# Two-layer transformer with four sequence mixers and a gated feed-forward network

A Trainium2 kernel in Tile, and a series of changes to it. Each change is traced through the code, then its result is given.

The kernel keeps activations feature-major in eight tiles of 128 partitions by 640 tokens and runs two layers, each with four mixers, a gated merge of their outputs and a feed-forward part. Most matmul weights arrive by DMA through `wraw`, `load_w` splits them into a high and a low part, and `gemm_fm` accumulates three products per tile in PSUM and leaves out the low-by-low term. ScalarE does most copies and the table functions, VectorE most of the remaining elementwise work, and GpSimd a few fills and masks in SBUF. Most temporaries come from pools with one shared tag each, chiefly `s` (12 slots), `d` (8), `q` (12) and the PSUM pools `pg` (2) and `pm` (4). The scheduler derives all semaphores from the tile accesses and hands a freed slot to the next first write of its tag.

## The inputs

The reference program's inputs, by name, type and shape:

~~~text
x_prompt: float32 [1, 128, 1024]
x_sample: float32 [1, 512, 1024]
c: float32 [1, 1024]
state_gdn: float32 [1, 2, 2, 4, 128, 128]
cache_diff_k: float32 [1, 2, 4, 256, 128]
cache_diff_v: float32 [1, 2, 4, 256, 128]
state_hgrn: float32 [1, 2, 2, 4, 128, 128]
cache_na_k: float32 [1, 2, 8, 256, 64]
cache_na_v: float32 [1, 2, 8, 256, 64]
c_ctx: float32 [1024]
w_ada: float32 [2, 1024, 6144]
b_ada: float32 [2, 6144]
norm1_g: float32 [2, 1024]
w_in: float32 [2, 1024, 11792]
gdn_conv_w: float32 [2, 1536, 5]
gdn_A_log: float32 [2, 2, 4]
gdn_dt_bias: float32 [2, 2, 4]
gdn_norm_g: float32 [2, 128]
diff_lambda: float32 [2, 4, 64]
diff_norm_g: float32 [2, 128]
hgrn_lb_logits: float32 [2, 2, 512]
hgrn_norm_g: float32 [2, 128]
na_rpb: float32 [2, 8, 15, 31]
w_branch: float32 [2, 4, 512, 1024]
w_out: float32 [2, 1024, 1024]
norm2_g: float32 [2, 1024]
w_ffn_gate: float32 [2, 1024, 2816]
w_ffn_up: float32 [2, 1024, 2816]
w_ffn_down: float32 [2, 2816, 1024]
final_norm_g: float32 [1024]
~~~

## The kernel

This version passes the check below. Parts that the changes do not touch are left out, as marked.

~~~python
import math
from contextlib import ExitStack
import numpy as np
import concourse.bass as bass
import concourse.tile as tile
from concourse import mybir
F32 = mybir.dt.float32
F32R = mybir.dt.float32r
I32 = mybir.dt.int32
ACT = mybir.ActivationFunctionType
ALU = mybir.AluOpType
AX = mybir.AxisListType
PSUM = bass.MemoryType.PSUM
DRAM = bass.MemoryType.DRAM
L, D, TP, TL, T = 2, 1024, 128, 512, 640
HT = T // 2
PAST, DFF, NFF = 256, 2816, 22
EPS = 1e-6
NEG = -1e30
WIN = ((0, 23), (8, 31), (24, 31), (40, 24))
BOFF = (0, 184, 184, 432)
NBIAS = 624
LAM0 = [0.8 - 0.6 * math.exp(-0.3 * l) for l in range(L)]
def sk(ap, off, *dims):
    return bass.AP(tensor=ap.tensor, offset=ap.offset + off, ap=[list(ap.ap[0])] + [list(d) for d in dims])
def bc(ap, n):
    return bass.AP(tensor=ap.tensor, offset=ap.offset, ap=[list(d) for d in ap.ap] + [[0, n]])
def bc1(ap, n):
    d = [list(x) for x in ap.ap]
    return bass.AP(tensor=ap.tensor, offset=ap.offset, ap=[d[0], [0, n]] + d[1:])
class Net:
    def __init__(self, tc, I, O, depth=L, dbg=False):
        self.tc, self.nc, self.I, self.O, self.depth, self.dbg = tc, tc.nc, I, O, depth, dbg
        nc = tc.nc
        self.mm, self.tp = nc.tensor.matmul, nc.tensor.transpose
        self.v, self.a, self.g = nc.vector, nc.scalar, nc.gpsimd
    def S(self, name, w=T, dt=F32):
        t = self.s.tile([128, 648], dt, tag="s", name=name)
        return t[:, :w]
    def Q(self, name, w=128, dt=F32):
        t = self.q.tile([128, 128], dt, tag="q", name=name)
        return t[:, :w]
    def Dt(self, name, dt=F32):
        return self.d.tile([128, 2, T], dt, tag="d", name=name)
    def M(self, name):
        return self.pm.tile([128, 512], F32, tag="m", name=name)
    def G2(self, name):
        return self.pg.tile([128, 2, 512], F32, tag="g", name=name)
    def sm(self, name, n, dt=F32):
        return self.small.tile([128, n], dt, tag=f"{name}", name=name)
    def load_w(self, src, n=1024):
        raw = self.wraw.tile([128, 1024], F32, tag="raw", name="raw")
        self.nc.sync.dma_start(raw[:, :n], src)
        hi = self.whl.tile([128, 1024], F32R, tag="hi", name="whi")
        lo = self.whl.tile([128, 1024], F32R, tag="lo", name="wlo")
        self.a.copy(hi[:, :n], raw[:, :n])
        self.v.tensor_tensor(lo[:, :n], raw[:, :n], hi[:, :n].bitcast(F32), ALU.subtract)
        return hi, lo
    def gemm_fm(self, w, xs, kts, ps, M=128, woff=0, start=True, stop=True):
        mm = self.mm
        hi, lo = w
        nk = len(kts)
        for i, kt in enumerate(kts):
            xh, xl = xs[kt]
            a, b = hi[:, woff + i * M:woff + (i + 1) * M], lo[:, woff + i * M:woff + (i + 1) * M]
            for j in range(2):
                mm(ps[:M, j, :HT], a, xh[:, j * HT:(j + 1) * HT], start=start and i == 0, stop=False)
            for j in range(2):
                mm(ps[:M, j, :HT], a, xl[:, j * HT:(j + 1) * HT], start=False, stop=False)
            for j in range(2):
                mm(ps[:M, j, :HT], b, xh[:, j * HT:(j + 1) * HT], start=False, stop=stop and i == nk - 1)
    def proj(self, l, m):
        w = self.load_w(self.I['win'][l, m])
        ps = self.G2("pin")
        self.gemm_fm(w, self.h, range(8), ps)
        return ps
    def proj_tok(self, l, i):
# ... lines 78 to 80 left out
        for t in range(5):
            p = pa if t < 4 else pb
            o = p.rearrange("p a (b c) -> p (a b) c", b=2)[:, t % 4, :]
            for k in range(8):
                hi, lo = ws[k // 4]
                c = slice((k % 4) * 256, (k % 4) * 256 + 256)
                xh, xl = self.h[k]
                ts = slice(t * 128, t * 128 + 128)
                self.mm(o, xh[:, ts], hi[:, c], start=k == 0, stop=False)
                self.mm(o, xh[:, ts], lo[:, c], start=False, stop=False)
                self.mm(o, xl[:, ts], hi[:, c], start=False, stop=k == 7)
        return pa.rearrange("p a (b c) -> p (a b) c", b=2), pb.rearrange("p a (b c) -> p (a b) c", b=2)
    def split(self, src, hi, lo):
        self.a.copy(hi, src)
        self.v.tensor_tensor(lo, src, hi.bitcast(F32), ALU.subtract)
    def rsqrt(self, x, n, name):
        v = self.v
        y = self.sm(f"{name}_y", n)
        t = self.sm(f"{name}_t", n)
        i = self.sm(f"{name}_i", n, I32)
        v.tensor_scalar(i, x.bitcast(I32), 1, None, ALU.logical_shift_right)
        v.tensor_scalar(y.bitcast(I32), i, -1, 0x5F3759DF, ALU.mult, ALU.add)
        for _ in range(4):
            v.scalar_tensor_tensor(t, y, -0.5, y, ALU.mult, ALU.mult)
            v.tensor_tensor(t, t, x, ALU.mult)
            v.scalar_tensor_tensor(y, t, 1.5, y, ALU.add, ALU.mult)
        return y
    @staticmethod
    def two(ap):
        return ap.rearrange("p (a b) -> p a b", a=2)
    def rstd_rows(self, xs):
        v, a = self.v, self.a
        acc = None
        for k in range(8):
            sq = self.S("sq")
            a.square(sq, xs[k])
            if acc is None:
                acc = sq
            else:
                v.tensor_tensor(acc, acc, sq, ALU.add)
        ps = self.M("pss")
# ... lines 122 to 133 left out
    def norm_mod(self, xs, gain, shift):
# ... lines 135 to 137 left out
        for k in range(8):
# ... lines 139 to 143 left out
            hi = self.hp.tile([128, T], F32R, tag="hh", name="hh")
            lo = self.hp.tile([128, T], F32R, tag="hl", name="hl")
            self.split(h, hi, lo)
            self.h.append((hi, lo))
    def silu_c(self):
        cs = []
        for g in range(2):
            c = self.Dt("cond").rearrange("p a b -> p (a b)")[:, :D]
            self.nc.sync.dma_start(c, self.I['cond'][g])
            th = self.Dt("condt").rearrange("p a b -> p (a b)")[:, :D]
            self.a.activation(th, c, ACT.Tanh, scale=0.5)
            self.v.scalar_tensor_tensor(c, th, 1.0, c, ALU.add, ALU.mult)
            cs.append(c)
        return cs
    def ada(self, l, cs, ms, mod):
        for m in ms:
            raw = self.wraw.tile([128, 1024], F32, tag="raw", name="raw")
            self.nc.sync.dma_start(raw, self.I['wada'][l, m])
            for g in range(2):
                junk = self.Dt("junk").rearrange("p a b -> p (a b)")[:, :D]
                self.v.tensor_tensor_reduce(junk, raw, cs[g], 0.5, 0.0, ALU.mult, ALU.add, mod[:, m, g:g + 1])
        a0, a1 = ms[0], ms[-1] + 1
        self.v.tensor_tensor(mod[:, a0:a1, :], mod[:, a0:a1, :], bc(self.bada[:, l, a0:a1], 2), ALU.add)
    def put_oT(self, oT, kt, ps, cols, scale, view=None):
        hi, lo = oT[kt][:, 0, cols] if view is None else view(oT[kt], 0), oT[kt][:, 1, cols] if view is None else view(oT[kt], 1)
        if scale is None:
            self.a.copy(hi, ps)
            self.v.tensor_tensor(lo, ps, hi.bitcast(F32), ALU.subtract)
        else:
            self.a.activation(hi, ps, ACT.Copy, scale=scale)
            self.v.scalar_tensor_tensor(lo, ps, scale, hi.bitcast(F32), ALU.mult, ALU.subtract)
    def gate_tok(self, l, i):
        pa, pb = self.proj_tok(l, i)
        z = self.Dt("z").rearrange("p a b -> p (a b)").rearrange("p (b c) -> p b c", c=256)
        th = self.Dt("zt").rearrange("p a b -> p (a b)").rearrange("p (b c) -> p b c", c=256)
        for p, o in ((pa[:, :4], slice(0, 4)), (pb[:, 0:1], slice(4, 5))):
            self.a.activation(th[:, o], p, ACT.Tanh, scale=0.5)
            self.v.scalar_tensor_tensor(z[:, o], th[:, o], 1.0, p, ALU.add, ALU.mult)
        return z
    def gated_norm_out(self, o, z, hc, eps, oT, kt, gvec):
        v, a = self.v, self.a
        ss = self.sm("gss", 5)
        sq = self.Q("gsq")
        for t in range(5):
            a.activation(sq, o[:, t * 128:(t + 1) * 128], ACT.Square, accum_out=ss[:, t:t + 1])
        ms = self.sm("gms", 5)
        v.tensor_scalar(ms, ss, 4.0 / 128, 4 * eps, ALU.mult, ALU.add)
        r = self.rsqrt(ms, 5, "grs")
        for t in range(5):
            c = slice(t * 128, (t + 1) * 128)
            v.scalar_tensor_tensor(o[:, c], o[:, c], r[:, t:t + 1], z[:, t, hc * 128:(hc + 1) * 128], ALU.mult, ALU.mult)
        ps, p2 = self.M("goT"), self.M("goT2")
        for t in range(5):
            self.tp(ps[:, t * 128:(t + 1) * 128] if t < 4 else p2[:, :128], o[:, t * 128:(t + 1) * 128], self.ident)
        self.put_oT(oT, kt, ps, slice(0, 512), gvec)
        self.put_oT(oT, kt, p2[:, :128], slice(512, 640), gvec)
    def a_small(self, l):
        v, a, I = self.v, self.a, self.I
        raw = self.wraw.tile([128, 1024], F32, tag="raw", name="raw")
        self.nc.sync.dma_start(raw[:, :128], I['wab'][l])
        w = self.sm("wabh", 128, F32R), self.sm("wabl", 128, F32R)
        self.split(raw[:, :128], *w)
        ps = self.G2("pab")
        self.gemm_fm(w, self.h, range(8), ps, M=16)
        ab = self.S("ab")
        a.copy(self.two(ab[:16]), ps[:16, :, :HT])
        pt = self.M("pabt")
        for t in range(5):
            self.tp(pt[:, t * 16:(t + 1) * 16], ab[:16, t * 128:(t + 1) * 128], self.ident[:16, :16])
        abt = self.sm("abt", 80)
        v.tensor_copy(abt, pt[:, :80])
        abv = abt.rearrange("p (t c) -> p t c", t=5)
        f = lambda n: self.sm(n, 40)
        u, e, w1, r, d = f("a_u"), f("a_e"), f("a_w"), f("a_r"), f("a_d")
        q = lambda t: t.rearrange("p (t c) -> p t c", t=5)
        v.tensor_tensor(q(u), abv[:, :, 0:8], bc1(self.dtb[:, l, :], 5), ALU.add)
        a.activation(e, u, ACT.Abs)
        a.activation(e, e, ACT.Exp, scale=-1.0)
        v.tensor_scalar(w1, e, 1.0, None, ALU.add)
        a.activation(r, w1, ACT.Ln)
        v.tensor_scalar(d, w1, -1.0, 1e-30, ALU.add, ALU.max)
        v.reciprocal(d, d)
        v.tensor_tensor(r, r, e, ALU.mult)
        v.tensor_tensor(r, r, d, ALU.mult)
        v.scalar_tensor_tensor(u, u, 0.0, r, ALU.max, ALU.add)
        g = f("a_g")
        gv = g.rearrange("p (d t h) -> p t d h", d=2, t=5)
        ea = self.sm("a_ea", 8)
        a.activation(ea, self.alog[:, l, :], ACT.Exp)
        v.tensor_scalar(ea, ea, -1.0, None, ALU.mult)
        for dr in range(2):
            v.tensor_tensor(gv[:, :, dr], q(u)[:, :, dr * 4:dr * 4 + 4], bc1(ea[:, dr * 4:dr * 4 + 4], 5), ALU.mult)
        be = f("a_b")
        bv = be.rearrange("p (d t h) -> p t d h", d=2, t=5)
        for dr in range(2):
            a.activation(bv[:, :, dr], abv[:, :, 8 + dr * 4:12 + dr * 4], ACT.Tanh, scale=0.5)
        v.tensor_scalar(be, be, 0.5, 0.5, ALU.mult, ALU.add)
        pe = self.M("peg")
        for i, (m, dr) in enumerate(((self.Ui, 0), (self.Ls, 0), (self.ones, 0), (self.Li, 1), (self.Us, 1), (self.ones, 1))):
            self.mm(pe[:, i * 20:(i + 1) * 20], m, g[:, dr * 20:(dr + 1) * 20], start=True, stop=True)
        eg = self.sm("a_eg", 120)
        a.activation(eg, pe[:, :120], ACT.Exp)
        ng = self.sm("a_ng", 120)
        v.tensor_scalar(ng, eg, -1.0, None, ALU.mult)
        self.g_, self.be, self.eg, self.ng = g, be, eg, ng
    def col(self, t, ty, tile_, h):
        i = ty * 20 + tile_ * 4 + h
        return t[:, i:i + 1]
    def conv_silu(self, l, ch, ps):
        v, a = self.v, self.a
        raw = self.S("craw", 646)
        for c in ((0, 2), (130, 132), (644, 646)):
            self.g.memset(raw[:, c[0]:c[1]], 0.0)
        a.copy(raw[:, 2:130], ps[:, 0, 0:128])
        a.copy(raw[:, 132:324], ps[:, 0, 128:320])
        a.copy(raw[:, 324:644], ps[:, 1, 0:320])
        c = self.S("cacc", 642)
        w = self.convw
        v.tensor_scalar(c, raw[:, 0:642], w[:, ch, 0:1], None, ALU.mult)
        for j in range(1, 5):
            v.scalar_tensor_tensor(c, raw[:, j:j + 642], w[:, ch, j:j + 1], c, ALU.mult, ALU.add)
        th = self.S("cth", 642)
        a.activation(th, c, ACT.Tanh, scale=0.5)
        v.scalar_tensor_tensor(c, th, 1.0, c, ALU.add, ALU.mult)
        return c
    def a_head(self, l, h):
# ... lines 270 to 273 left out
        for i in range(3):
            c = self.conv_silu(l, i * 4 + h, self.proj(l, i * 4 + h))
            ps, p2 = self.M("pat"), self.M("pat2")
            for t in range(5):
                o = 0 if t == 0 else 130 + (t - 1) * 128
                self.tp(ps[:, (t - 1) * 128:t * 128] if t else p2[:, :128], c[:, o:o + 128], self.ident)
            tk = self.S("atok")
            if i < 2:
                for t in range(5):
                    src = ps[:, (t - 1) * 128:t * 128] if t else p2[:, :128]
                    a.activation(sq, src, ACT.Square, accum_out=ss[:, i * 5 + t:i * 5 + t + 1])
                ms = self.sm("ams", 5)
# ... lines 286 to 292 left out
                for t in range(5):
                    self.tp(ps[:, (t - 1) * 128:t * 128] if t else p2[:, :128], tk[:, t * 128:t * 128 + 128], self.ident)
                f = self.S("afm")
                a.copy(f[:, 128:], ps)
                v.tensor_copy(f[:, :128], p2[:, :128])
                toks.append((tk, f))
            else:
                a.mul(tk[:, 128:], ps, 0.5)
                v.tensor_scalar(tk[:, :128], p2[:, :128], 0.5, None, ALU.mult)
# ... lines 302 to 304 left out
    def a_batch(self, sysm):
        v, a = self.v, self.a
        f4 = lambda t: t.rearrange("p (t c) -> p t c", t=4)
        t0, h0 = sysm[0][:2]
        if sysm[1][0] != t0:
            pick = lambda t, ty: t[:, ty * 20:(ty + 1) * 20].rearrange("p (t h) -> p t h", h=4)[:, t0:t0 + 4, h0]
        else:
            pick = lambda t, ty: t[:, ty * 20:(ty + 1) * 20].rearrange("p (t h) -> p t h", h=4)[:, t0, :]
        gf, gb = self.S("gmf", 512), self.S("gmb", 512)
        v.tensor_tensor(f4(gf), bc1(self.Ui, 4), bc(pick(self.g_, 0), 128), ALU.mult)
# ... lines 315 to 318 left out
        E = self.S("E", 512)
# ... lines 320 to 325 left out
        bm, bl = self.S("bm", 512), self.S("bl", 512)
        self.g.tensor_tensor(f4(bm), bc1(self.Us, 4), bc(pick(self.be, 0), 128), ALU.mult)
        self.g.tensor_tensor(f4(bl), bc1(self.Ls, 4), bc(pick(self.be, 1), 128), ALU.mult)
        self.g.tensor_tensor(bm, bm, bl, ALU.add)
        B = self.S("B", 512)
        v.tensor_tensor(B, pk, E, ALU.mult)
        v.tensor_tensor(B, B, bm, ALU.mult)
        AU, AL = self.S("AU", 512), self.S("AL", 512)
# ... lines 334 to 336 left out
        GX = self.Dt("GX").rearrange("p a b -> p (a b)")
        GT = self.Dt("GT").rearrange("p a b -> p (a b)")
        def vw(t, m, off=0, n=512):
            return sk(t, off, [2 * m, n // (2 * m)], [512 + m, 2], [1, m])
        def co(t, m):
            return sk(t, m, [2 * m, 512 // (2 * m)], [512 - m, 2], [1, m])
        def nat(t, m):
            return t.rearrange("p (n h i) -> p n h i", h=2, i=m)
        C = self.S("C", 512)
# ... lines 346 to 355 left out
        for lv in range(1, 7):
            m = 1 << lv
            C = self.S("C", 512)
# ... lines 359 to 363 left out
            W = self.S("W", 512)
# ... lines 365 to 369 left out
            if lv < 6:
                pt = self.M("pT")
                R = self.S("R", 512)
# ... lines 373 to 380 left out
    def a_latent(self, l, h, qf, kf, kt, vt, o):
        v, a = self.v, self.a
        AU, AL, GX = self.a_batch([(t, h, qf[:, t * 128:t * 128 + 128], kf[:, t * 128:t * 128 + 128]) for t in range(1, 5)])
        vn = [None, None]
        SS = self.Dt("SS")
        for dr in range(2):
            vn[dr] = self.S("vn", 512)
            order = (1, 2, 3, 4) if dr == 0 else (4, 3, 2, 1)
            st = lambda t: SS[:, dr, (t - 1) * 128:t * 128]
            self.nc.sync.dma_start(st(order[0]), self.I['sgdn'][l, dr, h])
            for n, t in enumerate(order):
# ... lines 392 to 396 left out
                self.mm(px[:, 128:256], GX[:, (1 - dr) * 512 + (t - 1) * 128:(1 - dr) * 512 + t * 128], x, start=True, stop=True)
                v.tensor_scalar(vn[dr][:, c], px[:, 128:256], self.col(self.be, dr, t, h), None, ALU.mult)
                if n < 3:
                    kd = self.Q("kd")
# ... lines 401 to 414 left out
    def a_prompt(self, l, sysm):
        v, a = self.v, self.a
        AU, AL, GX = self.a_batch([(0, h, s[0], s[1]) for h, s in enumerate(sysm)])
        for h, (qf, kf, kt, vt, o) in enumerate(sysm):
# ... lines 419 to 421 left out
            for dr in range(2):
                self.mm(po[:, dr * 128:dr * 128 + 128], GX[:, (1 - dr) * 512 + h * 128:(1 - dr) * 512 + h * 128 + 128], vt, start=True, stop=True)
                vn[dr] = self.Q("pvn")
                v.tensor_scalar(vn[dr], po[:, dr * 128:dr * 128 + 128], self.col(self.be, dr, 0, h), None, ALU.mult)
                kd = self.Q("pkd")
                a.activation(kd, kt, ACT.Copy, scale=self.col(self.eg, dr * 3 + 1, 0, h))
# ... lines 428 to 435 left out
    def mix_a(self, l, oT):
# ... lines 437 to 439 left out
        pa = self.mx.tile([128, 4, 4, 128], F32, tag="apr", name="apr")
# ... lines 441 to 454 left out
    def lam(self, l):
        v, a = self.v, self.a
        p = self.sm("lmp", 128)
        r = self.sm("lmr", 2)
        src = self.dlam[:, l, :].rearrange("p (a b) -> p a b", a=4)
        v.tensor_tensor(p.rearrange("p (a b) -> p a b", a=2), src[:, 0::2, :], src[:, 1::2, :], ALU.mult)
        v.tensor_reduce(r, p.rearrange("p (a b) -> p a b", a=2), AX.X, ALU.add)
        a.activation(r, r, ACT.Exp)
        n = self.sm("lmn", 1)
        v.tensor_tensor(n, r[:, 1:2], r[:, 0:1], ALU.subtract)
        v.tensor_scalar(n, n, -LAM0[l], None, ALU.add)
        return n
# ... lines 467 to 479 left out
    def b_rows(self, q, K, nk, neglam):
# ... lines 481 to 484 left out
        for m in range(2):
# ... lines 486 to 494 left out
            if nb > 1:
                v.tensor_tensor(nm, mx[:, 0:1], mx[:, 1:2], ALU.max)
                v.tensor_scalar(nm, nm, -0.125, None, ALU.mult)
            else:
                v.tensor_scalar(nm, mx[:, 0:1], -0.125, None, ALU.mult)
            e = self.Dt("be").rearrange("p a b -> p (a b)")[:, :nk]
# ... lines 501 to 514 left out
    def mix_b(self, l, oT):
        v, a, nc = self.v, self.a, self.nc
        neglam = self.lam(l)
        for i in range(2):
# ... lines 519 to 523 left out
            for hc in range(2):
# ... lines 525 to 527 left out
                K = self.Dt("bK").rearrange("p a b -> p (a b)")
# ... lines 529 to 535 left out
                for t in range(5):
# ... lines 537 to 540 left out
                    PT = self.Dt("bPT").rearrange("p a b -> p (a b)")
                    for j in range(n):
                        dst = pt[:, j * 128:j * 128 + 128] if j < 4 else p2[:, (j - 4) * 128:(j - 3) * 128]
                        self.tp(dst, P[:, j * 128:j * 128 + 128], self.ident)
                    k4 = min(n, 4) * 128
                    a.copy(PT[:, :k4], pt[:, :k4])
                    if n > 4:
# ... lines 548 to 561 left out
                for t in range(5):
                    self.tp(ps[:, t * 128:(t + 1) * 128] if t < 4 else p2[:, :128], o[:, t * 128:(t + 1) * 128], self.ident)
                self.put_oT(oT, h, ps, slice(0, 512), self.gng[:, 1, l:l + 1])
                self.put_oT(oT, h, p2[:, :128], slice(512, 640), self.gng[:, 1, l:l + 1])
# ... lines 566 to 580 left out
    def mix_c(self, l, oT):
        v, a, nc = self.v, self.a, self.nc
        for i in range(2):
            pa, pb = self.proj_tok(l, 4 + i)
            vt = self.Dt("cv").rearrange("p a b -> p (a b)").rearrange("p (b c) -> p b c", c=256)
            a.copy(vt[:, 0:4], pa)
            a.copy(vt[:, 4:5], pb[:, 0:1])
            z = self.gate_tok(l, 6 + i)
            for hc in range(2):
                h = 2 * i + hc
                o = self.c_head(l, h, vt, hc)
                self.gated_norm_out(o, z, hc, 4 * EPS, oT, h, self.gng[:, 2, l:l + 1])
    def c_head(self, l, h, vt, hc):
        v, a, nc = self.v, self.a, self.nc
        f1 = lambda t: t.rearrange("p a b -> p (a b)")
        ps = self.proj(l, 24 + h)
        q = self.S("cq")
        a.activation(self.two(q), ps[:, :, :HT], ACT.Tanh, scale=0.5)
        v.scalar_tensor_tensor(self.two(q), self.two(q), 1.0, ps[:, :, :HT], ALU.add, ALU.mult)
        F, Kk = self.Dt("cF"), self.Dt("cK")
        for dr in range(2):
            ps = self.proj(l, 28 + dr * 4 + h)
# ... lines 603 to 607 left out
        RP, QS = self.Dt("cRP"), self.Dt("cQS")
# ... lines 609 to 612 left out
        AT = self.S("cAT")
        a3 = lambda t: t.rearrange("p (t c) -> p t c", t=5)
        ks = self.S("cks")
        v.tensor_tensor(ks, Kk[:, 0], Kk[:, 1], ALU.add)
        def pairs(Y, Z, put):
            pa, pb = self.M("pca"), self.M("pcb")
            for t in range(5):
                c = slice(t * 128, t * 128 + 128)
                self.mm(pa[:, c] if t < 4 else pb[:, :128], Y[:, c], Z[:, c], start=True, stop=True)
            put(pa.rearrange("p (t c) -> p t c", t=4), a3(AT)[:, 0:4], 4)
            put(pb[:, :128].rearrange("p (t c) -> p t c", t=1), a3(AT)[:, 4:5], 1)
        pairs(ks, q, lambda p, o, n: v.tensor_tensor(o, p, bc1(self.ident, n), ALU.mult))
        for lv in range(7):
            m = 1 << lv
            n = T // (2 * m)
            nat = lambda t: t.rearrange("p (n h i) -> p n h i", h=2, i=m)
            Y, Z = self.S("cY"), self.S("cZ")
            if lv == 0:
                v.tensor_copy(nat(Y), sk(Kf, 0, [2, n], [T + 1, 2], [1, 1]))
                v.tensor_tensor(sk(Z, 0, [2, n]), sk(q, 0, [2, n]), sk(f1(F), T, [2, n]), ALU.mult)
                v.tensor_tensor(sk(Z, 1, [2, n]), sk(q, 1, [2, n]), sk(f1(F), 1, [2, n]), ALU.mult)
            else:
                for hf, off in ((0, T), (1, m)):
                    a.activation(sk(Y, hf * m, [2 * m, n], [1, m]), sk(QSf, off, [2 * m, n], [1, m]), ACT.Exp)
# ... lines 637 to 639 left out
            mk = self.lev[lv].bitcast(I32)
            pairs(Y, Z, lambda p, o, n_: v.copy_predicated(o, bc1(mk, n_), p))
            w = sk(QSf, m, [2 * m, n], [T - m, 2], [1, m])
            v.tensor_tensor(w, w, sk(RPf, 0, [2 * m, n], [T + 2 * m - 1, 2], [0, m]), ALU.add)
            w = sk(RPf, 0, [2 * m, n], [T + m, 2], [1, m])
            v.tensor_tensor(w, w, sk(RPf, m, [2 * m, n], [T - 1, 2], [0, m]), ALU.add)
        fl = self.sm("cfl", 10)
        a.activation(fl[:, 0:5], sk(RPf, T + 127, [128, 5]), ACT.Exp)
        a.activation(fl[:, 5:10], sk(RPf, 0, [128, 5]), ACT.Exp)
        a.activation(RPf, RPf, ACT.Exp)
        a.activation(QSf, QSf, ACT.Exp)
# ... lines 651 to 653 left out
        SS = self.Dt("cSS")
        for dr in range(2):
            kd = self.S("ckd")
            pt, p2 = self.M("pck"), self.M("pck2")
            for t in range(5):
                c = slice(t * 128, t * 128 + 128)
                self.tp(pt[:, c] if t < 4 else p2[:, :128], QS[:, 1 - dr, c], self.ident)
            a.copy(kd[:, :512], pt)
            a.copy(kd[:, 512:], p2[:, :128])
            order = (0, 1, 2, 3, 4) if dr == 0 else (0, 4, 3, 2, 1)
            st = lambda t: SS[:, dr, (t - 1) * 128:t * 128]
            nc.sync.dma_start(st(order[1]), self.I['shgrn'][l, dr, h])
            pk = self.M("pcs")
            for n, t in enumerate(order[:4]):
# ... lines 668 to 670 left out
                if t == 0:
                    sn = self.Q("csn")
                    a.copy(sn, p)
                    nc.sync.dma_start(self.O['shgrn'][l, dr, h], sn)
                else:
                    v.scalar_tensor_tensor(st(order[n + 1]), st(t), fl[:, dr * 5 + t:dr * 5 + t + 1], p, ALU.mult, ALU.add)
        o = self.S("co")
        po, p2 = self.M("pco"), self.M("pco2")
        for t in range(5):
            c = slice(t * 128, t * 128 + 128)
            p = po[:, c] if t < 4 else p2[:, :128]
            self.mm(p, AT[:, c], vt[:, t, hc * 128:hc * 128 + 128], start=True, stop=t == 0)
            if t:
# ... lines 684 to 688 left out
    def mix_d(self, l, oT):
        v, a, nc = self.v, self.a, self.nc
        for hp in range(4):
            q, k = self.S("dq"), self.S("dk")
            ps = self.proj(l, 44 + hp)
            qv = q[:, 128:].rearrange("p (b r c) -> p r b c", b=4, c=16)
            pv = lambda j, c0, c1: ps[:, j, c0:c1].rearrange("p (r b c) -> p r b c", b=4, c=16)
            a.mul(q[:, :128], ps[:, 0, :128], 0.125)
            for b in range(4):
# ... lines 698 to 720 left out
            for hh in range(2):
# ... lines 722 to 726 left out
                P = self.Q("dP")
# ... lines 728 to 730 left out
                PT = self.Q("dPT")
# ... lines 732 to 736 left out
            for b, (k0, wc) in enumerate(WIN):
# ... lines 738 to 748 left out
                for hh in range(2):
# ... lines 750 to 760 left out
                    P = self.S("dPl", 512)
# ... lines 762 to 767 left out
                    PT = self.S("dPTl", 512)
                    a.copy(PT[:, :256], pt[:, :256])
                    v.tensor_copy(PT[:hn, 256:], pt[:hn, 256:])
                    oc = po[:, hh * 64:hh * 64 + 64]
                    for i in range(2):
                        self.mm(oc, PT[:, i * 128:i * 128 + 128], cv[:, i * 128 + hh * 64:i * 128 + hh * 64 + 64], start=i == 0, stop=False)
                    for i in range(2):
                        self.mm(oc, PT[:hn, 256 + i * 128:384 + i * 128], vw[:hn, i * 128 + hh * 64:i * 128 + hh * 64 + 64], start=False, stop=i == 1)
                    v.tensor_scalar(o[:, r_], oc, rc, None, ALU.mult)
                self.tp(po[:, 128:256], o, self.ident)
                vwf = lambda t, i: t[:, i, 128:].rearrange("p (r c) -> p r c", c=64)[:, :, 16 * b:16 * b + 16]
                self.put_oT(oT, hp, po[:, 128:256].rearrange("p (r c) -> p r c", c=16), None, None, view=vwf)
    def merge(self, l, n, oT, first):
        v, a = self.v, self.a
        xs = [(t[:, 0], t[:, 1]) for t in oT]
        for m in range(8):
            if m % 2 == 0:
                wb = self.load_w(self.I['wbr'][l, n, m // 2])
            ps = self.proj(l, 56 + n * 8 + m)
            th = self.S("mth")
            a.activation(self.two(th), ps[:, :, :HT], ACT.Tanh, scale=0.5)
            pp = self.G2("pbr")
            self.gemm_fm(wb, xs, range(4), pp, woff=(m % 2) * 512)
            if first:
                self.mg[m] = self.xp.tile([128, T], F32, tag="x", name="mrg")
                v.scalar_tensor_tensor(self.two(self.mg[m]), self.two(th), 1.0, pp[:, :, :HT], ALU.add, ALU.mult)
            else:
                v.scalar_tensor_tensor(self.two(th), self.two(th), 1.0, pp[:, :, :HT], ALU.add, ALU.mult)
                v.tensor_tensor(self.mg[m], self.mg[m], th, ALU.add)
    def gated_add(self, x, ps, gate, k):
        v = self.v
        for j, c, g in ((0, slice(0, 128), 0), (0, slice(128, 320), 1), (1, slice(320, 640), 1)):
            p = ps[:, j, c.start - j * HT:c.stop - j * HT]
            v.scalar_tensor_tensor(x[:, c], p, gate[:, k, g:g + 1], x[:, c], ALU.mult, ALU.add)
    def ffn(self, l, xs, gate):
        v, a = self.v, self.a
        chunks = [list(range(i, min(i + 4, NFF))) for i in range(0, NFF, 4)]
        acts = {}
        def up(c):
            for j in chunks[c]:
                ps = self.G2("pg1")
                self.gemm_fm(self.load_w(self.I['wg'][l, j]), self.h, range(8), ps)
                s = self.S("fs")
                a.activation(self.two(s), ps[:, :, :HT], ACT.Tanh, scale=0.5)
                v.scalar_tensor_tensor(self.two(s), self.two(s), 1.0, ps[:, :, :HT], ALU.add, ALU.mult)
                pu = self.G2("pu")
                self.gemm_fm(self.load_w(self.I['wu'][l, j]), self.h, range(8), pu)
                v.tensor_tensor(self.two(s), self.two(s), pu[:, :, :HT], ALU.mult)
                t = self.Dt("fa", F32R)
                hi, lo = t[:, 0], t[:, 1]
                self.split(s, hi, lo)
                acts[j] = (hi, lo)
        def down(c):
            js = chunks[c]
            n = len(js)
            for m in range(8):
                w = self.load_w(self.I['wd'][l, m, :, js[0] * 128:(js[-1] + 1) * 128], n * 128)
                ps = self.G2("pdn")
                self.gemm_fm(w, acts, js, ps)
                self.gated_add(xs[m], ps, gate, m)
        up(0)
        for c in range(1, len(chunks)):
            up(c)
            down(c - 1)
        down(len(chunks) - 1)
    def build(self):
        tc, nc, I, O = self.tc, self.nc, self.I, self.O
        v, a = self.v, self.a
        with ExitStack() as st:
            P = lambda **k: st.enter_context(tc.tile_pool(**k))
            cp = P(name="const", bufs=1)
            self.small = P(name="small", bufs=2)
            self.wraw = P(name="wraw", bufs=3)
            self.whl = P(name="whl", bufs=3)
            self.hp = P(name="hp", bufs=8)
            self.xp = P(name="xp", bufs=8)
            self.mx = P(name="mx", bufs=1)
            self.q = P(name="q", bufs=12)
            self.s = P(name="s", bufs=12)
            self.d = P(name="d", bufs=8)
            self.dr = P(name="dr", bufs=1, space=DRAM)
            self.pg = P(name="pg", bufs=2, space=PSUM)
            self.pm = P(name="pm", bufs=4, space=PSUM)
            def const(name, shape):
                t = cp.tile([128] + shape, F32, tag=name, name=name)
                src = I[name]
                if len(shape) == 2:
                    src = src.rearrange("p (a b) -> p a b", a=shape[0])
                nc.sync.dma_start(t, src)
                return t
            cst = const("cst", [17, 128])
            self.ident, self.ones, self.Ui, self.Us, self.Li, self.Ls = (cst[:, i] for i in range(6))
            self.lev = [cst[:, 6 + i] for i in range(7)]
            self.ident4 = cst[:, 13:17].rearrange("p a b -> p (a b)")
            self.rcos, self.rsin = const("rcos", [512]), const("rsin", [512])
            self.bada = const("bada", [L, 48])
            ng = const("ng", [5, 8])
            self.dtb, self.alog = const("dtb", [L, 8]), const("alog", [L, 8])
# ... lines 866 to 868 left out
            self.lb = cp.tile([128, L, 8], F32, tag="lb", name="lb")
            self.lbc = cp.tile([128, L, 8], F32, tag="lbc", name="lbc")
            self.lbp = cp.tile([128, L, 8], F32, tag="lbp", name="lbp")
            self.hgrn_bounds()
            xd = self.dr.tile([8, 128, T], F32, tag="xd", name="xd")
            cs = self.silu_c()
            mods = []
            for l in range(self.depth):
                mod = cp.tile([128, 48, 2], F32, tag=f"mod{l}", name=f"mod{l}")
# ... lines 878 to 881 left out
            for k in range(8):
                x = self.xp.tile([128, T], F32, tag="x", name="x")
                nc.sync.dma_start(x, I['xT'][k])
                xs.append(x)
            for l in range(self.depth):
                mod = mods[l]
                md = lambda i: mod[:, i * 8:(i + 1) * 8, :]
                self.convw = cp.tile([128, 12, 5], F32, tag="convw", name="convw")
                nc.sync.dma_start(self.convw, I['convw'][l].rearrange("p (a b) -> p a b", a=12))
                A1, A2, G1, G2_ = (cp.tile([128, 8, 2], F32, tag=n, name=n) for n in ("A1", "A2", "G1", "G2"))
# ... lines 892 to 902 left out
                for n, mix in ((0, self.mix_a), (2, self.mix_c), (1, self.mix_b), (3, self.mix_d)):
                    oT = [self.Dt("oT", F32R) for _ in range(4)]
                    mix(l, oT)
                    if self.dbg:
# ... lines 907 to 913 left out
                for k in range(8):
                    hi = self.hp.tile([128, T], F32R, tag="hh", name="mh")
                    lo = self.hp.tile([128, T], F32R, tag="hl", name="ml")
                    self.split(self.mg[k], hi, lo)
                    mg.append((hi, lo))
                xs = []
                for m in range(8):
                    x = self.xp.tile([128, T], F32, tag="x", name="x")
                    nc.sync.dma_start(x, xd[m] if l else I['xT'][m])
                    ps = self.G2("pwo")
                    self.gemm_fm(self.load_w(I['wo'][l, m]), mg, range(8), ps)
# ... lines 925 to 962 left out
def prep(x_prompt, x_sample, c, state_gdn, cache_diff_k, cache_diff_v, state_hgrn, cache_na_k, cache_na_v, c_ctx,
# ... lines 964 to 966 left out
    R = {}
# ... lines 968 to 971 left out
    def tiles(w):
        k, n = w.shape[1] // 128, w.shape[2] // 128
        return w.reshape(L, k, 128, n, 128).transpose(0, 3, 2, 1, 4).reshape(L, n, 128, k * 128)
    o = np.cumsum([0, 512, 512, 512, 512, 8, 8, 512, 512, 512, 512, 1024, 512, 512, 512, 512, 512, 4096])
    cols = lambda i, j=None: w_in[:, :, o[i]:o[(i if j is None else j) + 1]]
    win = [cols(0, 2), None, cols(6, 7), cols(9, 10), cols(13, 15), cols(16)]
    t = [tiles(w) for w in win if w is not None]
    pad = np.zeros((L, 4, 128, 1024), np.float32)
    R['win'] = f(np.concatenate([t[0], pad, t[1], t[2], pad, pad, t[3], t[4]], 1))
    def tok(w):
        return w.reshape(L, 2, 4, 128, 2, 256).transpose(0, 4, 1, 3, 2, 5).reshape(L, 2, 2, 128, 1024)
# ... lines 983 to 986 left out
    R['convw'] = f(gdn_conv_w.reshape(L, 12, 128, 5).transpose(0, 2, 1, 3).reshape(L, 128, 60))
    rep = lambda a: f(np.broadcast_to(a.reshape(1, -1), (128, a.size)))
    R['dtb'], R['alog'], R['dlam'] = rep(gdn_dt_bias), rep(gdn_A_log), rep(diff_lambda)
    R['bada'] = f(b_ada.reshape(L, 48, 128).transpose(2, 0, 1).reshape(128, -1))
# ... lines 991 to 1003 left out
OUTS = {'yT': (8, 128, T), 'sgdn': (L, 2, 4, 128, 128), 'cdk': (L, 4, 128, 128), 'cdv': (L, 128, 512),
        'shgrn': (L, 2, 4, 128, 128), 'cnk': (L, 4, 128, 128), 'cnv': (L, 4, 128, 128)}
def finish(r):
    y = r['yT'].reshape(D, T).T
    f = np.ascontiguousarray
    return (f(y[None, :TP]), f(y[None, TP:]), r['sgdn'][None], f(r['cdk'].transpose(0, 1, 3, 2)[None]),
            f(r['cdv'].reshape(L, 128, 4, 128).transpose(0, 2, 1, 3)[None]), r['shgrn'][None],
            f(r['cnk'].reshape(L, 8, 64, 128).transpose(0, 1, 3, 2)[None]),
            f(r['cnv'].reshape(L, 8, 64, 128).transpose(0, 1, 3, 2)[None]))
def kernel(**inputs):
    import concourse.bacc as bacc
    from concourse.bass_utils import run_bass_kernel_spmd
    arrays = prep(**{k: np.asarray(x) for k, x in inputs.items()})
    nc = bacc.Bacc("TRN2", target_bir_lowering=False, num_devices=1)
    I = {k: nc.dram_tensor(f"in_{k}", x.shape, mybir.dt.from_np(x.dtype), kind="ExternalInput").ap() for k, x in arrays.items()}
    O = {k: nc.dram_tensor(f"out_{k}", s, F32, kind="ExternalOutput").ap() for k, s in OUTS.items()}
    with tile.TileContext(nc) as tc:
        Net(tc, I, O).build()
    r = run_bass_kernel_spmd(nc, [{f"in_{k}": x for k, x in arrays.items()}], core_ids=[0])
    return finish({k: r.results[0][f"out_{k}"] for k in OUTS})
~~~

## The check

Each version is built for the chip and then run in the instruction-level simulator with its race detector on. The run must end, and the outputs must be finite and agree with the reference within bounds. A version can fail by a data race (a PSUM bank conflict among them), a semaphore race, a deadlock, NaN or inf, wrong values, a read of memory that it has not written, or a refusal by the build. The simulator fills memory that was never written with NaN and refuses most reads of bytes that still belong to an earlier tile. Tile gives a tile its slot at its first write; tiles of one tag take their slots in the order in which the code first writes them, while other ready work may be reordered; a deadlock over slots is found when the kernel is built.

## Change 1, to the kernel above

~~~diff
--- before.py
+++ after.py
@@ -801,7 +801,7 @@
             v.scalar_tensor_tensor(x[:, c], p, gate[:, k, g:g + 1], x[:, c], ALU.mult, ALU.add)
     def ffn(self, l, xs, gate):
         v, a = self.v, self.a
-        chunks = [list(range(i, min(i + 4, NFF))) for i in range(0, NFF, 4)]
+        chunks = [list(range(0, 8)), list(range(8, 15)), list(range(15, 22))]
         acts = {}
         def up(c):
             for j in chunks[c]:
@@ -813,8 +813,11 @@
                 pu = self.G2("pu")
                 self.gemm_fm(self.load_w(self.I['wu'][l, j]), self.h, range(8), pu)
                 v.tensor_tensor(self.two(s), self.two(s), pu[:, :, :HT], ALU.mult)
-                t = self.Dt("fa", F32R)
-                hi, lo = t[:, 0], t[:, 1]
+                if c != 1:
+                    t = self.Dt("fa", F32R)
+                    hi, lo = t[:, 0], t[:, 1]
+                else:
+                    hi, lo = self.S("fh", dt=F32R), self.S("fl", dt=F32R)
                 self.split(s, hi, lo)
                 acts[j] = (hi, lo)
         def down(c):
~~~

The change regroups the feed-forward tiles in `ffn` from six chunks into three of eight, seven and seven, and stores the middle chunk's split activations as `fh` and `fl` tiles of pool `s`. Two things are to be checked: whether the twelve slots of `s` can hold all that `up(1)` writes there until `down(1)` reads it, and whether the eight slots of `d` serve `fa` of the outer chunks.

`S` takes every tile from tag "s", and `self.s = P(name="s", bufs=12)`. For each `j` from 8 to 14, `up(1)` first writes `fs`, then `fh`, then `fl`. In `split` the copy fills `fh`; the subtraction reads `fs` and writes `fl`, so `fs` stays held until `fl` is written. After `split`, the only readers of `fh` and `fl` are the matmuls of `down(1)`, and each of its eight groups takes all seven pairs.

Indices 8 to 12 leave ten slots held. Index 13 adds `fs` and `fh`, which makes twelve, and its `fl` needs a thirteenth. That `fs` is released only by the subtraction that waits for this `fl`. The six `fh` and five `fl` are released only by `down(1)`, where even the group of m = 0 cannot finish without this `fl`. The circle is closed.

In `d`, chunk 0's eight `fa` fill `bufs=8`, and chunk 2's seven stand after `down(0)`, the reader of those eight. That order is sound, but `down(0)` reads no tile of `s` and frees nothing there. The build meets a deadlock over slots.

Verdict: it deadlocks.

Result: the version deadlocked.

~~~text
DeadlockException: Deadlock detected!
Tile G2_17735 (needed by I-17741, InstTensorScalarPtr from kernel.py::899) is waiting for a slot of tag 'G2' (without tag= or offset=, a tile's tag is its name) of pool 'const' (bufs=1); all of that tag's slots are held by G2_743.
Tile fl_15494 (needed by I-15496, InstTensorTensor from kernel.py::95) is waiting for a slot of tag 's' of pool 's' (bufs=12); all of that tag's slots are held by fh_14903, fh_15021, fh_15139, fh_15257, fh_15375, fh_15493, fl_14904, fl_15022, fl_15140, fl_15258, fl_15376, fs_15434.
Tile pdn_15621 (needed by I-15622, InstMatmult from kernel.py::67) is waiting for a slot of tag 'g' of pool 'pg' (bufs=2); all of that tag's slots are held by pg1_15497, pu_15555.
[cut]
~~~

## Change 2, to the kernel above

~~~diff
--- before.py
+++ after.py
@@ -813,8 +813,11 @@
                 pu = self.G2("pu")
                 self.gemm_fm(self.load_w(self.I['wu'][l, j]), self.h, range(8), pu)
                 v.tensor_tensor(self.two(s), self.two(s), pu[:, :, :HT], ALU.mult)
-                t = self.Dt("fa", F32R)
-                hi, lo = t[:, 0], t[:, 1]
+                if c != 1:
+                    t = self.Dt("fa", F32R)
+                    hi, lo = t[:, 0], t[:, 1]
+                else:
+                    hi, lo = self.S("fh", dt=F32R), self.S("fl", dt=F32R)
                 self.split(s, hi, lo)
                 acts[j] = (hi, lo)
         def down(c):
@@ -826,10 +829,11 @@
                 self.gemm_fm(w, acts, js, ps)
                 self.gated_add(xs[m], ps, gate, m)
         up(0)
-        for c in range(1, len(chunks)):
-            up(c)
-            down(c - 1)
-        down(len(chunks) - 1)
+        up(1)
+        down(0)
+        up(2)
+        down(1)
+        down(2)
     def build(self):
         tc, nc, I, O = self.tc, self.nc, self.I, self.O
         v, a = self.v, self.a
~~~

The change puts the split activations of chunk 1 in `fh` and `fl` tiles of pool `s`, and replaces the loop over chunks in `ffn` with a fixed sequence of `up` and `down` calls. Two things are to be checked: whether the calls written out cover every chunk in `chunks`, and whether the twelve slots of `s` hold chunk 1's `fh` and `fl` beside `fs` until `down(1)`.

The line `chunks = [list(range(i, min(i + 4, NFF))) for i in range(0, NFF, 4)]` stays, with `NFF` equal to 22. It makes six lists: five of four indices and a last one of two. The new calls name chunks 0, 1 and 2 only, so `up` and `down` treat indices 0 to 11. Indices 12 to 21 get no `wg` or `wu` product, no entry in `acts` and no `wd` product.

`gated_add` is the only line in `ffn` that adds to `xs[m]`, and it receives three partial sums that cover twelve of 22 tiles. Ten tiles of the feed-forward sum are missing from every feature and token, in every call of `ffn`.

In `s`, chunk 1 has four indices, so `fh` and `fl` hold eight slots. With `fs` of the fourth index the count is nine of twelve, and `up(2)` turns its `fs` over in the other four. In `d`, four `fa` of chunk 0 and four of chunk 2 fit in eight. Nothing blocks; the run ends with wrong values.

Verdict: it gives wrong values.

Result: the version gave wrong values.

~~~text
output 0 (1, 128, 1024): relative error 1.534e-01 (under 2e-2 is asked for); farthest at (0, 126, 210): -0.5241304636001587 for 0.5550602674484253
output 1 (1, 512, 1024): relative error 1.555e-01 (under 2e-2 is asked for); farthest at (0, 383, 272): 3.20035719871521 for 4.590001106262207
output 2 (1, 2, 2, 4, 128, 128): relative error 8.873e-02 (under 2e-2 is asked for); farthest at (0, 1, 1, 0, 81, 122): 1.9871187210083008 for 1.7826249599456787
output 3 (1, 2, 4, 128, 128): relative error 7.270e-02 (under 2e-2 is asked for); farthest at (0, 1, 0, 121, 3): -0.0700673907995224 for -0.55862957239151
output 4 (1, 2, 4, 128, 128): relative error 7.317e-02 (under 2e-2 is asked for); farthest at (0, 1, 0, 27, 65): 1.1916149854660034 for 0.7271726727485657
[cut]
~~~

## Change 3, to the kernel above

~~~diff
--- before.py
+++ after.py
@@ -801,7 +801,7 @@
             v.scalar_tensor_tensor(x[:, c], p, gate[:, k, g:g + 1], x[:, c], ALU.mult, ALU.add)
     def ffn(self, l, xs, gate):
         v, a = self.v, self.a
-        chunks = [list(range(i, min(i + 4, NFF))) for i in range(0, NFF, 4)]
+        chunks = [list(range(0, 8)), list(range(8, 15)), list(range(15, 22))]
         acts = {}
         def up(c):
             for j in chunks[c]:
@@ -813,8 +813,11 @@
                 pu = self.G2("pu")
                 self.gemm_fm(self.load_w(self.I['wu'][l, j]), self.h, range(8), pu)
                 v.tensor_tensor(self.two(s), self.two(s), pu[:, :, :HT], ALU.mult)
-                t = self.Dt("fa", F32R)
-                hi, lo = t[:, 0], t[:, 1]
+                if c != 1:
+                    t = self.Dt("fa", F32R)
+                    hi, lo = t[:, 0], t[:, 1]
+                else:
+                    hi, lo = self.S("fh", dt=F32R), self.S("fl", dt=F32R)
                 self.split(s, hi, lo)
                 acts[j] = (hi, lo)
         def down(c):
@@ -826,10 +829,11 @@
                 self.gemm_fm(w, acts, js, ps)
                 self.gated_add(xs[m], ps, gate, m)
         up(0)
-        for c in range(1, len(chunks)):
-            up(c)
-            down(c - 1)
-        down(len(chunks) - 1)
+        up(1)
+        down(0)
+        up(2)
+        down(1)
+        down(2)
     def build(self):
         tc, nc, I, O = self.tc, self.nc, self.I, self.O
         v, a = self.v, self.a
~~~

The change regroups `ffn` into three chunks of eight, seven and seven, keeps the middle chunk's split activations in `fh` and `fl` tiles of pool `s`, and writes the `up` and `down` calls out. Two things are to be checked: whether the written calls process each chunk once with `up` before `down`, and whether `s` has slots for every `fh`, `fl` and `fs` live before `down(1)`.

The three lists hold 0 to 7, 8 to 14 and 15 to 21, which together are the 22 indices of `NFF`. The calls written out are `up(0)`, `up(1)`, `down(0)`, `up(2)`, `down(1)`, `down(2)`. Each chunk has one `up` before its one `down`, and `gated_add` receives every partial sum once, so this place holds.

Chunk 1 has seven indices, each with an `fh` and an `fl` in tag "s", and `down(1)` is the only reader of both after `split`. That asks for fourteen lasting slots of the twelve in `self.s = P(name="s", bufs=12)`, with `fs` on top. After indices 8 to 12, ten are held. Index 13 writes `fs` (eleven) and `fh` (twelve). Its `fl` waits for a slot.

The subtraction in `split` that writes this `fl` is also the last reader of `fs`, so `fs` cannot go. The other eleven wait for `down(1)`, whose every group multiplies all seven pairs and so needs this `fl`. `down(0)` reads `fa` from `d` and releases nothing in `s`. No slot can come free, and the build deadlocks.

Verdict: it deadlocks.

Result: the version deadlocked.

~~~text
DeadlockException: Deadlock detected!
Tile G2_17735 (needed by I-17741, InstTensorScalarPtr from kernel.py::900) is waiting for a slot of tag 'G2' (without tag= or offset=, a tile's tag is its name) of pool 'const' (bufs=1); all of that tag's slots are held by G2_743.
Tile fl_15494 (needed by I-15496, InstTensorTensor from kernel.py::95) is waiting for a slot of tag 's' of pool 's' (bufs=12); all of that tag's slots are held by fh_14903, fh_15021, fh_15139, fh_15257, fh_15375, fh_15493, fl_14904, fl_15022, fl_15140, fl_15258, fl_15376, fs_15434.
Tile pdn_15621 (needed by I-15622, InstMatmult from kernel.py::67) is waiting for a slot of tag 'g' of pool 'pg' (bufs=2); all of that tag's slots are held by pg1_15497, pu_15555.
[cut]
~~~

## Change 4, to the kernel above

~~~diff
--- before.py
+++ after.py
@@ -801,7 +801,7 @@
             v.scalar_tensor_tensor(x[:, c], p, gate[:, k, g:g + 1], x[:, c], ALU.mult, ALU.add)
     def ffn(self, l, xs, gate):
         v, a = self.v, self.a
-        chunks = [list(range(i, min(i + 4, NFF))) for i in range(0, NFF, 4)]
+        chunks = [list(range(0, 8)), list(range(8, 15)), list(range(15, 22))]
         acts = {}
         def up(c):
             for j in chunks[c]:
@@ -826,10 +826,11 @@
                 self.gemm_fm(w, acts, js, ps)
                 self.gated_add(xs[m], ps, gate, m)
         up(0)
-        for c in range(1, len(chunks)):
-            up(c)
-            down(c - 1)
-        down(len(chunks) - 1)
+        up(1)
+        down(0)
+        up(2)
+        down(1)
+        down(2)
     def build(self):
         tc, nc, I, O = self.tc, self.nc, self.I, self.O
         v, a = self.v, self.a
~~~

The change regroups `ffn` into three chunks of eight, seven and seven, and writes the `up` and `down` calls out in place of the loop. Two things are to be checked: whether `down(0)` can release `fa` slots of `d` although `up(1)` comes before it in the code, and whether pool `s` and the weight and PSUM pools let `up(1)` advance while its `fa` tiles wait.

The eight `fa` of `up(0)` fill `self.d = P(name="d", bufs=8)`, so the first `fa` of `up(1)` waits for a release. `down(0)` reads only indices 0 to 7 and writes no tile of tag "d". In this kernel code order by itself binds first writes only within one tag, so its matmuls may go ahead of the waiting `split`. When the group of m = 7 has read them, all eight slots are free. Chunk 1's seven `fa` enter, chunk 2's first takes the eighth, and its other six follow `down(1)`, which reads chunk 1 alone.

A waiting `fa` holds back `split` and nothing earlier. `pg1` is read by the Tanh and by `scalar_tensor_tensor`, `pu` by the multiplication, and all three write `fs`; so both slots of `pg` and the three of each weight tag turn over. Only `fs` stays: seven tiles in twelve slots of `s`. All of `up(1)` reaches its `fs`, the `pdn` tiles of `down(0)` come next in tag "g", and `up(2)` repeats this with seven `fs`. Every waiting tile gets its slot.

Verdict: it passes the check.

Result: the version passed the check.
